# A change to a kernel

A Trainium2 kernel in raw Bass. Each change is traced through the code before it is run; then its result is given, and at the end why.

## The inputs

From the reference program:

~~~python
D_MODEL = 2048
BATCH = 1
SEQ = 256
DEPTH = 1
D_RNN = 2048
RNN_HEADS = 16
RNN_BLOCK = D_RNN // RNN_HEADS
CONV_WIDTH = 4
LRU_C = 8.0
MLA_HEADS = 16
Q_LORA = 512
KV_LORA = 512
QK_NOPE = 128
QK_ROPE = 64
V_HEAD = 128
ROPE_THETA = 10000.0
Q_BLOCK = 128
PEER_HEADS = 8
N_KEYS = 128
N_EXPERTS = N_KEYS * N_KEYS
D_KEY = 256
PEER_TOPK = 16
PEER_CHUNK = 128
DN_ALPHA = (2.0 * DEPTH) ** 0.25
DN_BETA = (8.0 * DEPTH) ** -0.25
LN_EPS = 1e-5
RMS_EPS = 1e-6
IN_WIDTHS = (D_RNN, D_RNN, Q_LORA, KV_LORA, QK_ROPE, D_MODEL, D_MODEL)
IN_COLS = sum(IN_WIDTHS)
IN_SPLITS = tuple(int(v) for v in np.cumsum(IN_WIDTHS)[:-1])
kernel_name = "hybrid_rglru_mla_peer_deepnorm_adaln"
~~~

The reference program's inputs, by name, type and shape:

~~~text
x: float32 [1, 256, 2048]
c: float32 [1, 2048]
positions: int32 [1, 256]
w_ada: float32 [1, 2048, 12288]
b_ada: float32 [1, 12288]
w_in: float32 [1, 2048, 9280]
conv_w: float32 [1, 4, 2048]
conv_b: float32 [1, 2048]
w_rg_a: float32 [1, 16, 128, 128]
b_rg_a: float32 [1, 2048]
w_rg_x: float32 [1, 16, 128, 128]
b_rg_x: float32 [1, 2048]
rg_lambda: float32 [1, 2048]
w_rnn_out: float32 [1, 2048, 2048]
q_norm_g: float32 [1, 512]
w_uq: float32 [1, 512, 3072]
kv_norm_g: float32 [1, 512]
w_ukv: float32 [1, 512, 4096]
w_mla_out: float32 [1, 2048, 2048]
w_o: float32 [1, 2048, 2048]
ln1_g: float32 [1, 2048]
ln1_b: float32 [1, 2048]
peer_wq: float32 [1, 2048, 2048]
peer_keys: float32 [1, 2, 128, 128]
peer_u: float32 [1, 16384, 2048]
peer_v: float32 [1, 16384, 2048]
ln2_g: float32 [1, 2048]
ln2_b: float32 [1, 2048]
~~~

## The kernel

This version passes the check below. Parts that the changes do not touch are left out, as marked.

~~~python
import math
from contextlib import ExitStack
import numpy as np
import concourse.bass as bass
from concourse import mybir
F32 = mybir.dt.float32
F32R = mybir.dt.float32r
U32 = mybir.dt.uint32
I32 = mybir.dt.int32
ALU = mybir.AluOpType
ACT = mybir.ActivationFunctionType
AX_X = mybir.AxisListType.X
P = 128
D = 2048
S = 256
NT = S // P
KT = D // P
# ... lines 18 to 28 left out
C_XR, C_GR, C_QC, C_KVC = 0, D, 2 * D, 2 * D + RANK
C_KR = C_KVC + RANK
C_GRNN = C_KR + ROPE
C_GMLA = C_GRNN + D
NORM_ROWS = ("ln1_g", "ln1_b", "ln2_b", "ln2_g")
UNIT = 2048
RING = 4
B_QC, B_KVC, B_XR, B_G, B_G2, B_RNN, B_MLA, B_O, B_WQ, B_END = 0, 1, 2, 10, 12, 18, 22, 26, 30, 34
ADA_UNITS = 2 * KT
SLOT_BASE = ADA_UNITS // RING - B_XR
# ... lines 39 to 66 left out
def layouts(a):
    w_in, w_ada = a["w_in"][0], a["w_ada"][0]
    first = w_ada[:, :2 * D].reshape(2, RING, 2, P, 2, 4, 512).transpose(5, 0, 1, 3, 2, 4, 6)
# ... lines 70 to 73 left out
    wide = range(0, D, 512)
# ... lines 75 to 96 left out
        self.eng, self.sem, self.base, self.n = eng, sem, 0, 0
# ... lines 98 to 109 left out
def build(nc, t, out):
    with ExitStack() as ctx:
        def sem(name):
            return ctx.enter_context(nc.semaphore(name))
        with nc.sbuf_tensor("front", [P, FRONT], F32) as front, nc.sbuf_tensor("arena", [P, ARENA], F32) as arena:
            pass
        split = {n: ctx.enter_context(nc.sbuf_tensor(f"split_{n}", [P, words], F32R)) for n, words in (
            ("ring", RING * UNIT), ("f0", 2 * D), ("between0", 2 * D), ("pada", 2 * D), ("ht", KT * S), ("w0", 4096), ("w1", 4096), ("between1", 2048),
            ("hg", KT * S), ("g0", KT * S), ("between2", KT * S), ("ot", KT * S))}
        ps = ctx.enter_context(nc.psum_tensor("ps", [P, 8, 512], F32))
        R_RING, R_MODS, R_PADA = 0, 8192, 16384
        R_HT, R_WORK, R_HG, R_G, R_OT, R_SM = 0, 4096, 14336, 18432, 26624, 30720
        def at(off, n):
            return arena[:, off:off + n]
# ... lines 124 to 132 left out
        ring = [infront(R_RING + UNIT * s, UNIT) for s in range(RING)]
        ring3 = [r.rearrange("p (t c) -> p t c", t=4) for r in ring]
        mods = [infront(R_MODS + D * i, D) for i in range(4)]
        pada = [infront(R_PADA + D * i, D) for i in range(2)]
        hT = at3(R_HT, KT, S)
        acc = at(R_G + KT * S, 2 * D).rearrange("p (j h c) -> p j h c", j=4, h=2)
        early_flat = [at(R_HG, D), at(R_HG + D, D), mods[0], pada[0], pada[1], mods[1]]
# ... lines 140 to 164 left out
        mv, rstd, shift = ([v[:, T, :] for T in range(NT)] for v in (mv2, rstd2, shift2.unsqueeze(2)))
# ... lines 166 to 172 left out
        W = R_WORK
# ... lines 174 to 176 left out
        uqr = at3(R_G, LT, HEADS * ROPE)
        o_qr, o_qrs = R_G + 4096, R_G + 6144
        vv = [at3(R_OT + S * h, NT, VH) for h in range(HEADS)]
# ... lines 180 to 192 left out
        krw = at3(R_OT, KT, 2 * ROPE)
        half_flat = [infront(R_MODS + 3 * D + 1024 * i, 1024) for i in range(2)]
        half_w = [w.rearrange("p (t c) -> p t c", t=4) for w in half_flat]
        ada_acc = at(W + 9216, 1024)
        ada_raw = [at(o, 1024) for o in (R_G + 6144, R_G + 7168, R_G + 2048)]
# ... lines 198 to 202 left out
        wg_flat = [at(R_G + 3072 + 512 * k, 512) for k in range(2)]
        wg = at(R_G + 3072, 1024).rearrange("p (g h c) -> p g h c", g=2, h=4)
        def quad(off, j):
            return infront(off + S * j, S)
        x1 = [at(W + D * i, D) for i in range(NT)]
        h2 = [at(W + 2 * D + D * i, D) for i in range(NT)]
        keysT = at3(W + 8448, 2, P)
        stage, cand, onehot = at(W + 9216, 2 * NK), at3(W + 9472, TOPK, TOPK), at3(W + 9728, 2 * TOPK, TOPK)
        tk = [R_SM + 2 + K_MASK]
        def tk_at(n):
            tk[0] += n
            assert tk[0] <= R_SM + 2 + K_ROT
            return at(tk[0] - n, n)
        tops, topi, topf = tk_at(2 * TOPK), tk_at(2 * TOPK).bitcast(U32), tk_at(2 * TOPK)
        best, bestj, ranki, rankf, keyf = tk_at(TOPK), tk_at(TOPK).bitcast(U32), tk_at(2 * TOPK).bitcast(U32), tk_at(2 * TOPK), tk_at(2 * TOPK)
        negbest, gexp, gsum, ginv = tk_at(1), tk_at(TOPK), tk_at(1), tk_at(1)
        wo_t = [at(R_OT + 1024 * b, 1024) for b in range(2)]
        S_HT, S_HG, S_OT, S_MIX = (
            (split[h][:, :], split[l][:, :], off) for h, l, off in (
                ("f0", "ht", R_HT), ("w1", "hg", R_HG), ("ht", "ot", R_OT), ("w1", "g0", R_G)))
        fresh = split["between0"]
        def head_high(i):
            if i % 2 == 0:
                return (split["g0"][:, 0:1024] if i < 26 else fresh[:, 1024:2048]), split["g0"][:, 1024:2048]
            return fresh[:, 3072:4096], (split["hg"][:, 3072:4096] if i < 26 else fresh[:, 0:1024])
        def by_tile(part):
            return part.rearrange("p (k s) -> p k s", k=KT)
        whi = [split["pada"][:, UNIT * i:UNIT * (i + 1)] for i in range(2)]
        wlo = [split["ring"][:, UNIT * i:UNIT * (i + 1)] for i in range(RING)]
        reused = [pada[1], mods[0], at(R_G, D), at(R_G + D, D)]
        wslot = ring + [pada[0]] + reused + [at(R_G + 3 * D, D), mods[3]] + reused + [pada[0]]
        wslot3 = [w.rearrange("p (t c) -> p t c", t=4) for w in wslot]
        ln_cols = colA[:, 0:2 * KT]
        g_col, b_col = colA[:, 32:32 + KT], colA[:, 48:48 + KT]
        ln1 = [at(R_HG, D), at(R_HG + D, D)]
        ln2 = [at(R_G + 2 * D, D), at(R_OT, D)]
        ln_t = at(R_OT + D, D)
        norm_rows = arena[0:4, R_G + 2 * D:R_G + 3 * D]
        zeros = colA
        zeros4 = zeros.unsqueeze(1).to_broadcast([P, 4, P])
        qT = [at3(R_G + KT * S + 1024 * i, 4, S) for i in range(2)]
        uslot = [at(R_HG, D), at(R_HG + D, D), mods[1], mods[2]] + ring
        vslot = [at(R_G + 3 * D, D)] + reused + [pada[0], at(R_HT, D), at(R_HT + D, D)]
        first_u = (0, 1, 2, 3, 4, 5, 6, 7, 0, 1, 2, 3, 4, 5, 6, 7)
        diag = [at(W + 8192 + P * i, P) for i in range(8)]
        in_cst, in_par, in_pos, in_xT, in_kr = (sem(n) for n in ("in_cst", "in_par", "in_pos", "in_xT", "in_kr"))
        in_ring = [sem(f"in_ring{i}") for i in range(RING)]
        in_head = [sem(f"in_head{i}") for i in range(2)]
        in_wg, in_x2, in_ln1, in_rows, in_keys = (sem(n) for n in ("in_wg", "in_x2", "in_ln1", "in_rows", "in_keys"))
        rows_need, rows_ok, ln2_rows_ok = (sem(n) for n in ("rows_need", "rows_ok", "ln2_rows_ok"))
        in_ln_cols = sem("in_ln_cols")
        in_wq = {u: sem(f"in_wq{u}") for u in (4, 5, 6, 7, 8, 9, 10, 15)}
        half_done, score0_done, half_ok, h2T1_out = (sem(n) for n in ("half_done", "score0_done", "half_ok", "h2T1_out"))
        in_early = [sem(f"in_early{i}") for i in range(6)]
        in_uv = sem("in_uv")
        halves_used = sem("halves_used")
        in_ada = [sem(f"in_ada{i}") for i in range(3)]
        in_ada2 = [sem(f"in_ada2_{i}") for i in range(4)]
        mod_used, col_ok = sem("mod_used"), sem("col_ok")
        in_u = [sem(f"in_u{i}") for i in range(8)]
        in_v = [sem(f"in_v{i}") for i in range(8)]
        dve_s, act_s, pool_s = sem("dve_self"), sem("act_self"), sem("pool_self")
        rope_ok = sem("rope_ok")
        pool_gate, dve_gate = sem("pool_gate"), sem("dve_gate")
        ada_used = sem("ada_used")
        sigc_ok, y_need, y_ok = (sem(n) for n in ("sigc_ok", "y_need", "y_ok"))
        r_ok, sin_ok = sem("angles_ok"), sem("sin_ok")
        acc_ok, modc_done, hT_ok = (sem(n) for n in ("acc_ok", "modc_done", "hT_ok"))
        unit_used, out_act, out_dve = (sem(n) for n in ("unit_used", "out_act", "out_dve"))
        kr_done, kr_out, krot_done, kr_ok = (sem(n) for n in ("kr_done", "kr_out", "krot_done", "kr_ok"))
        sq_ok, ssq_done, std_ok, lat_ok = (sem(n) for n in ("sq_ok", "ssq_done", "std_ok", "lat_ok"))
        in_uqr, q_done, q_out, q_rot, q_rotout = (sem(n) for n in ("in_uqr", "q_done", "q_out", "q_rot", "q_rotout"))
        h_qk, h_qkout, h_v, h_vout = (sem(f"h_{n}") for n in ("qk", "qkout", "v", "vout"))
        h_s, h_neg, h_exp, h_p, h_t, h_tout, h_o, h_oout = (sem(f"h_{n}") for n in ("s", "neg", "exp", "p", "t", "tout", "o", "oout"))
        xc_ok, gates_done, gates_out, tanh_ok, sqrt_ok, gelu_in, gelu_ok, hg_ok, in_gate_ok = (sem(n) for n in (
            "xc_ok", "gates_done", "gates_out", "tanh_ok", "sqrt_ok", "gelu_in", "gelu_ok", "hg_ok", "in_gate_ok"))
        mod_done, mod_ok, mix_ok, mix_t, mix_hi = (sem(n) for n in ("mod_done", "mod_ok", "mix_ok", "mix_t", "mix_hi"))
        var_ok, std1_ok, h2T_done, h2T_out = (sem(n) for n in ("var_ok", "std1_ok", "h2T_done", "h2T_out"))
        sc_done, sc_out, stage_ok, best_ok, gexp_ok, topk_ok, zero_ok = (sem(n) for n in (
            "sc_done", "sc_out", "stage_ok", "best_ok", "gexp_ok", "topk_ok", "zero_ok"))
        shift_ok, norm_ok, norm1_ok = sem("shift_ok"), sem("norm_ok"), sem("norm1_ok")
# ... lines 284 to 292 left out
        def _(sp):
            sp.dma_start(at(o_par, P + 24 + 6 * KT), t["par"]).then_inc(in_par, 16)
            def ada(j, i, first):
                for s in range(RING):
                    if not first:
                        sp.wait_ge(ada_used, i * 8 + (16 * j + 2 * (s - 3)))
                    sp.dma_start(ring[s], t["ada_first"][bass.ds(i * (RING * P) + (8 * j + s) * P, P), :]).then_inc(in_ring[s], 16)
# ... lines 300 to 303 left out
            for j in range(4):
                if j == 0:
                    ada(0, 0, True)
                    sp.dma_start(at(R_HT, KT * S), t["xT"]).then_inc(in_xT, 16)
                with sp.Fori(1 if j == 0 else 0, 2) as i:
                    ada(j, i, False)
                for c, b in enumerate((B_QC, B_KVC, B_XR)):
                    if j >= 2:
                        sp.wait_ge(unit_used, 3 * j - 5 + c)
# ... lines 313 to 316 left out
                if j == 0:
                    sp.dma_start(at(R_OT, KT * 2 * ROPE), t["w_kr"]).then_inc(in_kr, 16)
            def units(w, g, b):
                for s in range(RING):
                    sp.wait_ge(unit_used, b * RING + (s - 3))
                    sp.dma_start(ring[s], t[w][bass.ds(g * (RING * P) + s * P, P), :]).then_inc(in_ring[s], 16)
            sp.dma_start(at(R_G, LT * HEADS * ROPE), t["w_uqr"]).then_inc(in_uqr, 16)
            sp.wait_ge(ada_used, 2 * ADA_UNITS)
            for s in range(RING):
                sp.dma_start(ring[s][:, 0:1024], half_unit(1, s)).then_inc(in_ring[s], 16)
# ... lines 327 to 335 left out
            def unit_load(b, s):
                sp.wait_ge(unit_used, 4 * b + s - 3)
                sp.dma_start(ring[s], input_unit(b, s)).then_inc(in_ring[s], 16)
# ... lines 339 to 342 left out
            for s in range(RING):
# ... lines 344 to 359 left out
            for b in range(B_XR + 3 + HEADS // 2, B_RNN):
                for s in range(RING):
                    unit_load(b, s)
            with sp.Fori(0, 4) as g:
                units("w_rnn_out_u", g, g + B_RNN)
            sp.dma_start(at(W + 8448, 2 * NK), t["keysT"]).then_inc(in_keys, 16)
            with sp.Fori(0, 2) as g:
                units("w_mla_out_u", g, g + B_MLA)
            sp.wait_ge(mod_used, 8 * KT)
            sp.dma_start(at3(W, NT, D), t["x"][0].rearrange("(t p) c -> p t c", p=P)).then_inc(in_x2, 16)
            sp.dma_start(ln_cols, t["ln1_c"]).then_inc(in_ln_cols, 16)
            with sp.Fori(2, 4) as g:
                units("w_mla_out_u", g, g + B_MLA)
            sp.wait_ge(unit_used, 4 * (B_RNN + 4))
            for i, n in enumerate(("ln1_g", "ln1_b")):
                sp.dma_start(ln1[i], bass.AP(t[n].tensor, t[n].offset, [[0, P], [1, D]])).then_inc(in_ln1, 16)
            with sp.Fori(0, 4) as g:
                units("w_o_u", g, g + B_O)
            def query_weights(u, landed):
                sp.dma_start(wslot[u], t["peer_wq_u"][u * P:(u + 1) * P, :]).then_inc(landed, 16)
            sp.wait_ge(slo_ok, 16)
            query_weights(9, in_wq[9])
            sp.wait_ge(modc_done, 12)
            query_weights(10, in_wq[10])
            for s in range(RING):
                sp.wait_ge(unit_used, 4 * B_WQ + s - 3)
                query_weights(s, in_ring[s])
            for u in (4, 5, 7, 8):
                query_weights(u, in_wq[u])
            sp.wait_ge(out_dve, 14)
            query_weights(6, in_wq[6])
            sp.wait_ge(unit_used, 4 * B_WQ + 5)
            query_weights(15, in_wq[15])
            for s in range(RING):
                sp.wait_ge(unit_used, 4 * B_WQ + s + 6)
                query_weights(11 + s, in_wq[5 + s])
            sp.wait_ge(sc_done, 4)
            for i, n in enumerate(NORM_ROWS):
                sp.dma_start(norm_rows[i:i + 1, :], t[n]).then_inc(in_rows, 16)
            for T in range(NT):
                for c in range(4):
                    sp.wait_ge(ln2_ok, 4 * T + c + 1)
                    sp.dma_start(out[0, T * P:(T + 1) * P, c * 512:(c + 1) * 512], x1[T][:, c * 512:(c + 1) * 512]).then_inc(in_out, 16)
            sp.wait_ge(in_out, 64 * NT)
        @block.gpsimd
        def _(pool):
            me = Chain(pool, pool_s)
            pool.wait_ge(rope_ok, 1)
            for i in range(4 * KT):
                if i >= 3:
                    pool.wait_ge(mod_used, i - 2)
                pool.dma_start(ada_raw[i % 3], ada_v[:, i % KT:i % KT + 1, 2 * D + 1024 * (i // KT):2 * D + 1024 * (i // KT + 1)].rearrange("p t c -> p (t c)")
                               ).then_inc(in_ada[i % 3], 16)
            def ada_load(n, kt):
                pool.wait_ge(mod_used, n * KT + (4 * KT + kt - 3))
                pool.dma_start(ada_raw2[kt % 4], ada_v[:, kt:kt + 1, bass.ds(n * 1024 + 4 * D, 1024)].rearrange("p t c -> p (t c)")
                               ).then_inc(in_ada2[kt % 4], 16)
            pool.wait_ge(h_oout, HEADS)
# ... lines 418 to 420 left out
            for e in range(TOPK):
# ... lines 422 to 428 left out
                elif s >= 4:
                    pool.wait_ge(unit_used, 4 * B_WQ + s - 3)
                pool.indirect_dma_start(uslot[s], None, t["peer_u"][0], bass.IndirectOffsetOnAxis(arena[:, o_idx + e:o_idx + e + 1].bitcast(U32), 0)
                                        ).then_inc(in_u[s], 16)
            def index_group(ix, H, e):
                pool.sem_inc(pool_gate, 1)
                me.do(pool.tensor_copy(ix[:, e % 8:e % 8 + GROUP], arena[:, bass.ds(H * TOPK + (o_idx + e), GROUP)].bitcast(U32)))
                me.wait()
                pool.sem_inc(pool_gate, 1)
            def u_group(H, ahead, q):
                e = ahead * TOPK + q * GROUP
                if q == 0:
                    pool.wait_ge(topk_ok, H + (ahead + 1))
                pool.wait_ge(dots_done, H * TOPK + (e + GROUP))
                index_group(idxu, H, e)
                for s in range(e % 8, e % 8 + GROUP):
                    pool.indirect_dma_start(uslot[s], None, t["peer_u"][0], bass.IndirectOffsetOnAxis(idxu[:, s:s + 1], 0)).then_inc(in_u[s], 16)
            def v_group(H, q):
                e = q * GROUP
                pool.wait_ge(pv_done, H * TOPK + (e + GROUP))
                index_group(idxv, H, e)
                for s in range(e % 8, e % 8 + GROUP):
                    pool.indirect_dma_start(vslot[s], None, t["peer_v"][0], bass.IndirectOffsetOnAxis(idxv[:, s:s + 1], 0)).then_inc(in_v[s], 16)
            def first_v(s):
                pool.wait_ge(unit_used, 4 * B_WQ + (10, 12, 13, 14, 15, 16, 16, 16)[s])
                pool.indirect_dma_start(vslot[s], None, t["peer_v"][0], bass.IndirectOffsetOnAxis(arena[:, o_idx + s:o_idx + s + 1].bitcast(U32), 0)
                                        ).then_inc(in_v[s], 16)
            u_group(0, 1, 0)
            first_v(0)
            u_group(0, 1, 1)
            u_group(0, 1, 2)
            for s in (1, 2, 3):
                first_v(s)
            u_group(0, 1, 3)
            for s in (4, 5, 6, 7):
                first_v(s)
            for q in (2, 3):
                v_group(0, q)
            last = NT * PH - 1
            with pool.Fori(1, last - 2) as H:
                me.enter(H, 1, 2 * TOPK // GROUP)
                for q in range(TOPK // GROUP):
                    u_group(H, 1, q)
                    v_group(H, q)
            me.leave(last - 3)
            u_group(last - 1, 0, 0)
            v_group(last - 2, 0)
# ... lines 476 to 494 left out
            for u, v in ((12, 8), (13, None), (14, 9), (15, 10), (None, 11)):
                if u is not None:
                    one("peer_u", u, uslot, in_u)
                if v is not None:
                    pool.wait_ge(pv_done, last * TOPK + v + 1)
                    one("peer_v", v, vslot, in_v)
            v_group(last, 3)
        @block.tensor
        def _(pe):
# ... lines 504 to 506 left out
            def unit(b, s):
                o = psblock(b).rearrange("p b (h c) -> p (b h) c", h=2)
                pe.wait_ge(in_ring[s], 16 * (b + SLOT_BASE))
                w = ring[s][:, 0:1024].rearrange("p (t c) -> p t c", t=4)
# ... lines 511 to 514 left out
                last.then_inc(unit_used, 1)
# ... lines 516 to 529 left out
            def early_unit(j, c):
# ... lines 531 to 537 left out
                last.then_inc(unit_used, 1)
# ... lines 539 to 641 left out
            def head_unit(b, s):
# ... lines 643 to 661 left out
                last.then_inc(unit_used, 1)
# ... lines 663 to 689 left out
            def split_blocks(b0, src, evac, ready, first=0, rounds=2, between=None, behind=None):
                hi, lo = by_tile(src[0]), by_tile(src[1])
                with pe.Fori(first, rounds) as g:
                    for k2 in range(2):
# ... lines 694 to 697 left out
                        for s in range(RING):
# ... lines 699 to 710 left out
                            last.then_inc(unit_used, 1)
# ... lines 712 to 728 left out
            def attended_blocks(first, rounds, behind):
                split_blocks(B_MLA, S_OT, lambda g, k: pe.wait_ge(out_dve, g * 2 + (5 + k)),
                             first=first, rounds=rounds, ready=lambda s: pe.wait_ge(slo_ok, 12), behind=behind)
            def output_blocks(first, rounds, behind=None):
                split_blocks(B_O, S_MIX, lambda g, k: pe.wait_ge(out_dve, g * 2 + (9 + k)),
# ... lines 734 to 741 left out
            split_blocks(B_RNN, S_HG, lambda g, k: pe.wait_ge(out_dve, g * 2 + (1 + k)), ready=lambda s: pe.wait_ge(slo_ok, 8))
            modulation(1)
            def mixed_columns(j):
# ... lines 745 to 747 left out
                for a in range(4):
                    for T in range(NT):
                        last = pe.transpose(ps[:, 4 + 2 * (j % 2) + a // 2, a % 2 * S + T * P:a % 2 * S + (T + 1) * P],
                                            at(R_G + 1024 * j + 512 * T + P * a, P), ident)
# ... lines 752 to 760 left out
                    pe.wait_ge(mod_ok, 3)
                    mixed_columns(1)
                if k == 1 and s == 1:
                    mixed_columns(2)
            def behind_output(k, s):
                if k == 0 and s == 1:
                    mixed_columns(3)
            attended_blocks(0, 1, behind_first)
            attended_blocks(1, 2, behind_second)
            output_blocks(0, 1, behind_output)
            late_columns(6)
            output_blocks(1, 2)
            pe.wait_ge(in_keys, 16)
            pe.wait_ge(mod_ok, 3)
            pe.wait_ge(col_ok, 6)
            def normed_tile(c, T):
                pe.wait_ge(norm_ok if T == 0 else norm1_ok, c + 1)
                for a in range(4):
                    last = pe.transpose(ps[:, 4 + c, a * P:(a + 1) * P], x1[T][:, (4 * c + a) * P:(4 * c + a + 1) * P], ident)
                last.then_inc(h2T_done, 1)
            def query_unit(u, half=(0, 1, 2, 3), depth=(0, 1, 2, 3)):
                b, s = B_WQ + u // RING, u % RING
                o = psblock(b).rearrange("p b (h c) -> p (b h) c", h=2)
                if 11 <= u < 15:
                    pe.wait_ge(in_wq[u - 6], 32)
                elif u in in_wq:
                    pe.wait_ge(in_wq[u], 16)
                else:
                    pe.wait_ge(in_ring[s], 16 * (B_WQ + SLOT_BASE))
                for k in depth:
                    kt = 4 * s + k
                    for m in half:
                        last = mm(o[:, m, :], wslot3[u][:, k, m * P:(m + 1) * P], hT[:, kt, :], kt == 0 and m % 2 == 0, kt == KT - 1)
                return last
            def query_half(s, T):
                pe.wait_ge(h2T_out if T == 0 else h2T1_out, s + 1)
                for k in range(4):
                    kt = 4 * s + k
                    for m in range(2):
                        last = mm(ps[:, 0, m * S + T * P:m * S + (T + 1) * P], wslot3[s][:, k, m * P:(m + 1) * P], hT[:, kt, T * P:(T + 1) * P],
                                  kt == 0 and m == 0, kt == KT - 1)
                return last
            def scores(b):
                k = b % 2
                pe.wait_ge(out_act, B_RNN + 2 + b)
                pe.wait_ge(sc_out, 2 * b + 2)
                if b == 0:
# ... lines 808 to 814 left out
            pe.wait_ge(out_dve, 13)
            for s in range(RING):
                pe.wait_ge(*((in_ring[s], 16 * (B_WQ + SLOT_BASE))))
# ... lines 818 to 820 left out
            pe.wait_ge(out_dve, 14)
# ... lines 822 to 827 left out
            for s in range(RING):
                last = query_half(s, 1)
            last.then_inc(half_done, 1)
            query_unit(0, (2, 3)).then_inc(unit_used, 1)
            for s in range(1, RING):
                query_unit(s, (2, 3)).then_inc(unit_used, 1)
            for b in range(1, 4):
                pe.wait_ge(*((stage_ok, 1) if b == 1 else (out_act, B_RNN + b)))
                for s in range(RING):
                    query_unit(RING * b + s).then_inc(unit_used, 1)
# ... lines 838 to 841 left out
            def products(H, T, count=TOPK, end=False):
                for e in range(count):
# ... lines 844 to 846 left out
                    for j in range(4):
                        last = mm(ps[:, 4 * T + j, :], diag[q], vslot[q][:, j * 512:(j + 1) * 512], False, end and e == TOPK - 1)
                    last.then_inc(pv_done, 1)
            def last_products(H, T, count):
# ... lines 851 to 853 left out
                for j in range(4):
                    for e in range(TOPK - count, TOPK):
                        last = mm(ps[:, 4 * T + j, :], diag[e % 8], vslot[e % 8][:, j * 512:(j + 1) * 512], False, e == TOPK - 1)
# ... lines 857 to 886 left out
        def _(act):
# ... lines 888 to 895 left out
            A(lt[1], lt[0], ACT.Exp, scale=-1.0).then_inc(y_ok, 1)
            act.wait_ge(r_ok, 1)
            A(pt[3], pt[2], ACT.Sin).then_inc(sin_ok, 1)
            A(pt[4], pt[2], ACT.Sin, scale=0.5).then_inc(sin_ok, 1)
            def latent(b, off, bank):
                act.wait_ge(unit_used, 10 + b)
# ... lines 902 to 906 left out
            def channels_out(b, off, func=ACT.Copy):
                act.wait_ge(unit_used, 4 * (b + 1))
# ... lines 909 to 912 left out
            for i in range(2):
                act.wait_ge(ssq_done, i + 1)
                A(rs2[i], ps[:, 6 + i, 0:S], ACT.Sqrt, bias=eps_rms, scale=1.0 / RANK).then_inc(std_ok, 1)
# ... lines 916 to 920 left out
            def head_weight(i):
                b, s = B_SPLIT + i // RING, i % RING
# ... lines 923 to 925 left out
                else:
                    act.wait_ge(unit_used, 4 * b + s - 1 if i > 1 else 4 * B_XR + 5)
# ... lines 928 to 932 left out
                A(wh[0], ring[s][:, 0:1024], ACT.Copy)
                A(wh[1], ring[s][:, 1024:2048], ACT.Copy).then_inc(whi_ok, 1)
            head_weight(0)
            head_weight(1)
            act.wait_ge(unit_used, 4 * (B_XR + 2))
            A(infront(GR + 512, 512), ps[:, 3, :], ACT.Copy).then_inc(out_act, 1)
            def output(h):
                act.wait_ge(h_o, h + 1)
                A(at(R_OT + S * h, S), ps[:, 7, S:2 * S], ACT.Copy).then_inc(h_oout, 1)
# ... lines 942 to 952 left out
            def recurrence(g):
                for m in range(4):
                    me.do(A(quad(RR, m), quad(RR, m), ACT.Sigmoid, bias=ba_c[:, 4 * g + m:4 * g + m + 1]))
                for m in range(4):
                    last = A(quad(II, m), quad(II, m), ACT.Sigmoid, bias=bx_c[:, 4 * g + m:4 * g + m + 1])
                last.then_inc(in_gate_ok, 1)
                me.wait()
                for m in range(4):
                    last = A(quad(TP, m), quad(RR, m), ACT.Tanh, scale=sp4[:, 4 * g + m:4 * g + m + 1])
                last.then_inc(tanh_ok, 1)
                act.wait_ge(gelu_in, g + 1)
                A(at(GT, 1024), at(GT, 1024), ACT.Sigmoid, scale=GELU_S).then_inc(gelu_ok, 1)
                act.wait_ge(tanh_ok, g + 1)
                A(infront(TP, 1024), infront(TP, 1024), ACT.Sqrt).then_inc(sqrt_ok, 1)
                if g == 3:
                    act.wait_ge(unit_used, 4 * B_SPLIT + 26)
                for m in range(4):
                    last = A(at(R_HG + 1024 * g + S * m, S), quad(RR, m), ACT.Exp, scale=sigc[:, 4 * g + m:4 * g + m + 1])
                last.then_inc(decay_ok, 1)
            for h in range(HEADS):
# ... lines 973 to 981 left out
                A(at3(R_OT + S * (h - h % 2), 2, S)[:, :, h % 2 * VH:(h % 2 + 1) * VH], ps[:, 7, 0:2 * VH].rearrange("p (a c) -> p a c", a=2), ACT.Copy).then_inc(h_vout, 1)
# ... lines 983 to 992 left out
                A(sc[:, 0:P], sc[:, 0:P], ACT.Exp, bias=snm[:, 0:1], scale=SM_SCALE, accum_out=ssum[:, 0:1])
                A(sc[:, P:3 * P], sc[:, P:3 * P], ACT.Exp, bias=snm[:, 1:2], scale=SM_SCALE, accum_out=ssum[:, 1:2]).then_inc(h_exp, 1)
                if n == 0:
                    gate_out(g, 0)
                if n == 1:
                    channels_out(b, infront(XR, 1024)) if g < 3 else channels_out(b, at(R_G, 1024), ACT.Sigmoid)
                if n == 3:
                    channels_out(b, infront(GR + 1024 * ((g + 1) % 2), 1024)) if g < 3 else channels_out(b, at(R_G + 1024, 1024), ACT.Sigmoid)
# ... lines 1001 to 1005 left out
            def weight(g, b, s):
                act.wait_ge(in_ring[s], g * 32 + 16 * (b + SLOT_BASE))
                act.wait_ge(unit_used, g * 8 + (4 * b + s - 1))
                A(whi[s % 2], ring[s], ACT.Copy).then_inc(whi_ok, 1)
# ... lines 1010 to 1024 left out
            def branch_gate(g, b):
                k = b % 2
                act.wait_ge(unit_used, g * 8 + 4 * (b + 1))
                if b == B_G2:
                    act.wait_ge(mod_used, 4 * KT)
                A(arena[:, bass.ds(g * 2048 + (R_G + 2048 + 1024 * k), 1024)],
# ... lines 1031 to 1033 left out
            def modulation(ch):
                act.wait_ge(mod_done, ch + 1)
                A(mods[ch], ps[:, 4:8, :].rearrange("p b c -> p (b c)"), ACT.Copy).then_inc(mod_ok, 1)
# ... lines 1037 to 1043 left out
            def behind_first(k, s):
                if k == 0 and s == 1:
                    modulation(2)
                if k == 1 and s == 1:
                    mixed_high(0)
            def behind_second(k, s):
                if s == 1:
                    mixed_high(1 + k)
            def behind_output(k, s):
                if k == 0 and s == 1:
                    mixed_high(3)
            weights(B_MLA, rounds=1, behind=behind_first)
            weights(B_MLA, first=1, rounds=2, behind=behind_second)
            weights(B_O, rounds=1, behind=behind_output)
            for u in (2, 3, 4, 5, 6, 7):
                weight(0, B_O + 2 + u // RING, u % RING)
            def ln1_std(T):
                act.wait_ge(var_ok, T + 1)
                A(rstd[T][:, 0:1], mv[T][:, 1:2], ACT.Sqrt, bias=eps_ln).then_inc(std1_ok, 1)
            def norm(T, c, n):
                act.wait_ge(shift_ok, n)
                x = x1[T][:, 512 * c:512 * (c + 1)]
                A(x, x, ACT.Identity, bias=shift[T], scale=rstd[T][:, 1:2]).then_inc(norm_ok, 1)
            ln1_std(0)
            norm(0, 0, 1)
            norm(0, 1, 1)
            ln1_std(1)
            norm(0, 2, 1)
            norm(0, 3, 1)
            def stage_scores(H, ahead):
                A(stage, arena[:, bass.ds(H * (2 * NK) + (R_OT + ahead * 2 * NK), 2 * NK)], ACT.Copy).then_inc(stage_ok, 1)
            def gate_exp(H, ahead):
                act.wait_ge(best_ok, H + (ahead + 1))
                A(gexp, best, ACT.Exp, bias=negbest, accum_out=gsum).then_inc(gexp_ok, 1)
            def query(b):
                k = b % 2
                act.wait_ge(unit_used, 4 * (B_WQ + b + 1))
                if b >= 2:
                    act.wait_ge(sc_done, b - 1)
                A(at(R_G + KT * S + 1024 * k, 1024), ps[:, 2 * k:2 * k + 2, :].rearrange("p b c -> p (b c)"), ACT.Copy).then_inc(out_act, 1)
            def scores_out(b):
                act.wait_ge(sc_done, b + 1)
                for T in range(NT):
                    A(at(R_OT + D * T + 512 * b, 512), ps[:, 4 + 2 * (b % 2) + T, :], ACT.Copy).then_inc(sc_out, 1)
            def weigh(H, ahead, q):
                n, c0, c1 = ahead * (TOPK // GROUP) + q, q % 2 * GROUP, (q % 2 + 1) * GROUP
                act.wait_ge(z_ok, H * (TOPK // GROUP) + (n + 1))
                me.do(A(zs[:, c0:c1], zu[:, c0:c1], ACT.Sigmoid, scale=GELU_S))
                me.wait()
                for i in range(GROUP):
                    last = A(arena[:, bass.ds(H * TOPK + (o_gate + n * GROUP + i), 1)], zs[:, c0 + i:c0 + i + 1], ACT.Copy, scale=zg[:, c0 + i:c0 + i + 1])
                last.then_inc(a_ok, 1)
            def diagonals(H, q):
                act.wait_ge(a_ok, H * (TOPK // GROUP) + (q + 3))
                for i in range(GROUP):
                    e = q * GROUP + i
                    act.wait_ge(pv_done, H * TOPK + (e + 1))
                    A(diag[e % 8], ident, ACT.Copy, scale=arena[:, bass.ds(H * TOPK + (o_gate + e), 1)]).then_inc(diag_ok, 1)
# ... lines 1102 to 1108 left out
            for c in range(4):
                act.wait_ge(h2T_done, 4 + c + 1)
                for a in range(4):
                    kt = 4 * c + a
                    last = A(hT[:, kt, P:2 * P], ps[:, 4 + c, a * P:(a + 1) * P], ACT.Identity, bias=b_col[:, kt:kt + 1], scale=g_col[:, kt:kt + 1])
# ... lines 1114 to 1117 left out
            act.wait_ge(unit_used, 4 * (B_WQ + 1))
            A(at(R_G + KT * S + 512, 512), ps[:, 1, :], ACT.Copy).then_inc(out_act, 1)
# ... lines 1120 to 1157 left out
            def ln2_std(T):
                act.wait_ge(var_ok, T + 3)
                A(rstd[T][:, 0:1], mv[T][:, 1:2], ACT.Sqrt, bias=eps_ln).then_inc(std1_ok, 1)
# ... lines 1161 to 1194 left out
        def _(dve):
            me = Chain(dve, dve_s)
            V = dve
            TT, TS, STT = V.tensor_tensor, V.tensor_scalar, V.scalar_tensor_tensor
# ... lines 1199 to 1201 left out
            for o, n in ((KT, 2 * KT), (4 * KT, 2 * KT)):
                me.do(TS(modc[:, o:o + n], modc[:, o:o + n], 1.0, None, ALU.add))
# ... lines 1204 to 1206 left out
            def softplus():
                me.do(TS(lt[3], lam_c, -1.0, None, ALU.mult))
# ... lines 1209 to 1213 left out
                me.do(TS(lt[2], lt[1], 2.0, None, ALU.add))
# ... lines 1215 to 1221 left out
                me.do(TS(lt[4], lt[2], 1.0 / 19.0, None, ALU.mult))
# ... lines 1223 to 1227 left out
                me.do(TS(lt[3], lt[3], 0.0, 4.0, ALU.max, ALU.mult))
# ... lines 1229 to 1231 left out
                me.do(TS(sigc, sp4, -2.0, None, ALU.mult))
                me.wait()
            def angles():
# ... lines 1235 to 1237 left out
                me.do(TS(pt[1], pt[1], cst[:, K_INVF:K_INVF + 1], None, ALU.mult))
                me.wait()
                magic = 1.5 * 2.0 ** 23
                me.do(TS(pt[3], pt[1], 1.0 / (2.0 * math.pi), magic, ALU.mult, ALU.add))
                me.wait()
                me.do(TS(pt[3], pt[3], -magic, None, ALU.add))
# ... lines 1244 to 1252 left out
                me.do(TS(pt[2], pt[2], 3.1415925, -3.1415925, ALU.min, ALU.max))
                me.wait()
                dve.sem_inc(r_ok, 1)
            def sines():
# ... lines 1257 to 1260 left out
                me.do(TS(cosT, pt[4], -2.0, 1.0, ALU.mult, ALU.add))
            for j in range(4):
                part = at(R_G + KT * S + 1024 * j, 1024)
                for kt in range(KT):
                    i, s = kt // 8, kt // 2 % RING
                    if kt % 2 == 0:
                        dve.wait_ge(in_ring[s], j * 32 + 16 * (i + 1))
                    raw = ring[s][:, kt % 2 * 1024:(kt % 2 + 1) * 1024]
# ... lines 1269 to 1271 left out
                    else:
                        TS(part, raw, cact[:, 0:1], None, ALU.mult).then_inc(ada_used, 1)
# ... lines 1274 to 1280 left out
                for k in range(4):
                    h = at(R_HT + 1024 * j + S * k, S)
                    TS(h, h, sc1[:, k:k + 1], sh1[:, k:k + 1], ALU.mult, ALU.add).then_inc(hT_ok, 1)
# ... lines 1284 to 1305 left out
            def maxima(h):
# ... lines 1307 to 1314 left out
                TS(snm, smx, -SM_SCALE, None, ALU.mult).then_inc(h_neg, 1)
            def normalize(h):
# ... lines 1317 to 1319 left out
                me.do(TS(sc[:, 0:P], sc[:, 0:P], srec[:, 0:1], None, ALU.mult))
                TS(sc[:, P:3 * P], sc[:, P:3 * P], srec[:, 1:2], None, ALU.mult).then_inc(h_p, 1)
            for g in range(4):
                dve.wait_ge(q_rot, g + 1)
                x, xs = (at3(o + 512 * g, 2, S) for o in (o_qr, o_qrs))
                me.do(TT(x, x, cosT.unsqueeze(1).to_broadcast([P, 2, S]), ALU.mult))
                TT(xs, ps[:, 4 + g, :].rearrange("p (a s) -> p a s", a=2), sinT.unsqueeze(1).to_broadcast([P, 2, S]), ALU.mult).then_inc(q_rotout, 1)
# ... lines 1327 to 1331 left out
            def convolve(g):
                dve.wait_ge(out_act, 2 * g + B_XR + 1)
                xr = XR
                for m in range(4):
                    me.do(TS(quad(XC, m), quad(xr, m), conv_c[:, 48 + 4 * g + m:49 + 4 * g + m], convb_c[:, 4 * g + m:4 * g + m + 1], ALU.mult, ALU.add))
# ... lines 1337 to 1346 left out
            def gelu_argument(g):
# ... lines 1348 to 1351 left out
                me.do(TS(gt, gt, GELU_C, 1.0, ALU.mult, ALU.add))
# ... lines 1353 to 1375 left out
            def modulate(g, first, last):
                for kt in range(first, last):
# ... lines 1378 to 1382 left out
                    else:
                        TS(ada_acc, ada_raw[i % 3], cact[:, 0:1], None, ALU.mult).then_inc(mod_used, 1)
# ... lines 1385 to 1392 left out
            def low_channels(j):
                dve.wait_ge(unit_used, 4 * (B_XR + 1) + j + 1)
                low(S_HT, 1, j)
            def head_weight(i):
                s, wh = i % RING, head_high(i)
                dve.wait_ge(whi_ok, i + 1)
                for j in range(2):
                    part = slice(1024 * j, 1024 * (j + 1))
                    last = TT(wlo[s][:, part], ring[s][:, part], wh[j].bitcast(F32), ALU.subtract)
                last.then_inc(wlo_ok, 1)
            def weight(g, b, s):
                dve.wait_ge(whi_ok, g * 8 + (4 * (b - B_SPLIT) + s + 1))
                TT(wlo[s], ring[s], whi[s % 2].bitcast(F32), ALU.subtract).then_inc(wlo_ok, 1)
            def first_weight(s):
                dve.wait_ge(in_ring[s], 16 * (B_G2 + SLOT_BASE))
                V.tensor_copy(whi[s], ring[s]).then_inc(whi_ok, 1)
# ... lines 1409 to 1457 left out
            dve.wait_ge(unit_used, 4 * B_G2)
# ... lines 1459 to 1482 left out
            def chunk_rows(g, i):
                part = front[:, bass.ds(g * 1024 + o_acc2, 1024)]
                for kt in (2 * i, 2 * i + 1):
# ... lines 1486 to 1489 left out
                    else:
                        TS(part, ada_raw2[0], cact[:, 0:1], None, ALU.mult).then_inc(mod_used, 1)
# ... lines 1492 to 1497 left out
            dve.sem_inc(out_dve, 2)
# ... lines 1499 to 1504 left out
            def gT_at(k, g, j):
                return arena[:, bass.ds(g * 2048 + (R_G + 4096 * k + 1024 * j), 1024)]
            def gated(j, g, b):
                k = b % 2
                dve.wait_ge(unit_used, g * 8 + 4 * (b + 1))
                me.do(TT(gT_at(j, g, k), gT_at(j, g, k), ps[:, 2 * k:2 * k + 2, :].rearrange("p b c -> p (b c)"), ALU.mult))
                me.wait()
                dve.sem_inc(out_dve, 1)
# ... lines 1513 to 1530 left out
            def gated_out(g, b):
                k = b % 2
                dve.wait_ge(unit_used, g * 8 + 4 * (b + 1))
# ... lines 1534 to 1537 left out
                dve.sem_inc(out_dve, 1)
            def residual(g, b):
                k = b % 2
                for T in range(NT):
                    xs = arena[:, bass.ds(g * 1024 + (W + D * T + 512 * k), 512)]
                    me.do(STT(xs, xs, ALPHA, wo_t[k][:, T * 512:(T + 1) * 512], ALU.mult, ALU.add))
                me.wait()
                for T in range(NT):
                    me.do(V.bn_stats(arena[:, bass.ds(g * 12 + (o_bn[T] + 6 * k), 6)], arena[:, bass.ds(g * 1024 + (W + D * T + 512 * k), 512)]))
            def joined_affine(g, i):
                if i == 1:
                    mixed_low(3)
                if i == 2:
                    dve.wait_ge(in_ln1, 32)
                    dve.wait_ge(mod_ok, 3)
                    me.do(TT(ln_t, ln1[1], mods[2], ALU.mult))
                if i == 3:
                    me.wait()
                    me.do(TT(mods[1], mods[1], ln_t, ALU.add))
                if i == 5:
                    me.do(TT(mods[2], mods[2], ln1[0], ALU.mult))
# ... lines 1559 to 1574 left out
            def last_gate(T):
                me.do(TT(wo_t[1][:, T * 512:(T + 1) * 512], ps[:, 2 + T, :], mods[0][:, 1536:2048], ALU.mult))
                me.wait()
            def last_stats(T):
                xs = x1[T][:, 1536:2048]
                me.do(STT(xs, xs, ALPHA, wo_t[1][:, T * 512:(T + 1) * 512], ALU.mult, ALU.add))
                me.wait()
                me.do(V.bn_stats(bn6[T][:, 3, :], xs))
                me.wait()
                V.bn_aggr(mv[T], bn6[T][:, :, :]).then_inc(var_ok, 1)
            def last_scale(T):
                dve.wait_ge(std1_ok, T + 1)
                me.do(V.reciprocal(rstd[T][:, 1:2], rstd[T][:, 0:1]))
                me.wait()
                TS(shift[T], mv[T][:, 0:1], rstd[T][:, 1:2], -1.0, ALU.mult, ALU.mult).then_inc(shift_ok, 1)
            dve.wait_ge(unit_used, 4 * B_WQ)
            last_gate(0)
            last_stats(0)
            last_gate(1)
            dve.sem_inc(out_dve, 1)
            last_scale(0)
            last_stats(1)
            last_scale(1)
            dve.wait_ge(shift_ok, 2)
            for c in range(4):
                dve.wait_ge(h2T_done, c + 1)
                for a in range(4):
                    kt = 4 * c + a
                    last = TS(hT[:, kt, 0:P], ps[:, 4 + c, a * P:(a + 1) * P], g_col[:, kt:kt + 1], b_col[:, kt:kt + 1], ALU.mult, ALU.add)
                last.then_inc(h2T_out, 1)
            for c in range(4):
                xs = x1[1][:, 512 * c:512 * (c + 1)]
                TS(xs, xs, rstd[1][:, 1:2], shift[1], ALU.mult, ALU.add).then_inc(norm1_ok, 1)
            def topk(H):
                top_halves(H)
                top_pairs()
                experts(H)
                expert_gates(H)
            halves = [(stage[:, a * NK:(a + 1) * NK], tops[:, a * TOPK:(a + 1) * TOPK], topi[:, a * TOPK:(a + 1) * TOPK]) for a in range(2)]
            pairs = [(cand.rearrange("p a b -> p (a b)"), best, bestj)]
            def hold():
                me.wait()
                dve.sem_inc(dve_gate, 1)
            def top16(lots):
                for v, vo, io in lots:
                    me.do(V.max(vo[:, 0:8], v))
                hold()
                for v, vo, io in lots:
                    me.do(V.max_index(io[:, 0:8], vo[:, 0:8], v))
                hold()
                for v, vo, io in lots:
                    me.do(V.match_replace(v, vo[:, 0:8], v, -3.0e38))
                hold()
                for v, vo, io in lots:
                    me.do(V.max(vo[:, 8:16], v))
# ... lines 1630 to 1636 left out
            def top_pairs():
# ... lines 1638 to 1643 left out
                TS(negbest, best[:, 0:1], -1.0, None, ALU.mult).then_inc(best_ok, 1)
            def experts(H):
                me.wait()
                me.do(TS(ranki[:, 0:TOPK], bestj, 4, None, ALU.logical_shift_right))
                me.do(TS(ranki[:, TOPK:], bestj, 15, None, ALU.bitwise_and))
                me.wait()
                me.do(V.tensor_copy(rankf, ranki))
                me.wait()
                me.do(TT(onehot, rankf.unsqueeze(2).to_broadcast([P, 2 * TOPK, TOPK]),
                         cst[:, K_IOTA:K_IOTA + TOPK].unsqueeze(1).to_broadcast([P, 2 * TOPK, TOPK]), ALU.is_equal))
                me.wait()
                oh4 = onehot.rearrange("p (a k) c -> p a k c", a=2)
                me.do(TT(oh4, oh4, topf.rearrange("p (a c) -> p a c", a=2).unsqueeze(2).to_broadcast([P, 2, TOPK, TOPK]), ALU.mult))
                me.wait()
                me.do(V.tensor_reduce(keyf, onehot, AX_X, ALU.add))
                me.wait()
                STT(arena[:, bass.ds(H * TOPK + o_idx, TOPK)].bitcast(U32), keyf[:, 0:TOPK], float(NK), keyf[:, TOPK:], ALU.mult, ALU.add
                    ).then_inc(topk_ok, 1)
            def expert_gates(H):
                dve.wait_ge(gexp_ok, H + 1)
                me.do(V.reciprocal(ginv, gsum))
                me.wait()
                me.do(TS(arena[:, bass.ds(H * TOPK + o_gate, TOPK)], gexp, ginv, None, ALU.mult))
            def affine(T):
                me.do(TT(h2[T], x1[T], mods[2], ALU.mult))
                me.wait()
                me.do(TT(h2[T], h2[T], mods[1], ALU.add))
            affine(0)
            topk(0)
            affine(1)
            dve.wait_ge(h2T1_out, 4)
            V.memset(zeros, 0.0).then_inc(zero_ok, 1)
            me.wait()
            dve.sem_inc(dots_done, 2 * GROUP)
            def gelu_of(H, q):
                c0, c1 = q % 2 * GROUP, (q % 2 + 1) * GROUP
                dve.wait_ge(dots_done, H * TOPK + (q * GROUP + 3 * GROUP))
                z, u = zraw[:, c0:c1], zu[:, c0:c1]
                me.do(TT(u, z, z, ALU.mult))
                me.do(TT(zg[:, c0:c1], z, arena[:, bass.ds(H * TOPK + (o_gate + q * GROUP), GROUP)], ALU.mult))
                me.wait()
                me.do(TS(u, u, GELU_C, 1.0, ALU.mult, ALU.add))
                me.wait()
                TT(u, u, z, ALU.mult).then_inc(z_ok, 1)
            for e in range(TOPK):
                s, q = first_u[e], e // GROUP
                if e % GROUP == 0:
                    dve.wait_ge(a_ok, q + 1)
                dve.wait_ge(in_u[s], 16 * (first_u[:e + 1].count(s)))
                V.tensor_tensor_reduce(uslot[s], uslot[s], h2[0], 1.0, 0.0, ALU.mult, ALU.add, zraw[:, e % 8:e % 8 + 1]).then_inc(dots_done, 1)
                if e % GROUP == GROUP - 1:
                    gelu_of(0, q)
# ... lines 1696 to 1708 left out
            def normalized(T):
                dve.wait_ge(var_ok, T + 3)
                for c in range(4):
                    cs = slice(512 * c, 512 * (c + 1))
                    me.do(STT(x1[T][:, cs], x1[T][:, cs], mv[T][:, 0:1], ln2[0][:, cs], ALU.subtract, ALU.mult))
                    if c == 0:
                        dve.wait_ge(std1_ok, T + 3)
                        me.do(V.reciprocal(rstd[T][:, 1:2], rstd[T][:, 0:1]))
                    me.wait()
                    STT(x1[T][:, cs], x1[T][:, cs], rstd[T][:, 1:2], ln2[1][:, cs], ALU.mult, ALU.add).then_inc(ln2_ok, 1)
            def residual_of(T, cs):
                me.wait()
                me.do(STT(x1[T][:, cs], x1[T][:, cs], ALPHA, h2[T][:, cs], ALU.mult, ALU.add))
                me.wait()
                me.do(V.bn_stats(bn6[T][:, cs.start // 512, :], x1[T][:, cs]))
            def chunk(c):
                return slice(512 * c, 512 * (c + 1))
            def gated_sum(T, c):
                dve.wait_ge(y_done, 4 * T + c + 1)
                me.do(TT(h2[T][:, chunk(c)], ps[:, 4 * T + c, :], mods[3][:, chunk(c)], ALU.mult))
# ... lines 1729 to 1734 left out
            def norm_row(n, op):
                dve.wait_ge(rows_ok, n + 1)
                for T in range(NT):
                    me.do(TT(x1[T], x1[T], ps[:, 0:4, :].rearrange("p b c -> p (b c)"), op))
                me.wait()
                dve.sem_inc(rows_need, 1)
            def first_stats():
# ... lines 1742 to 1744 left out
                V.bn_aggr(mv[0], bn6[0][:, :, :]).then_inc(var_ok, 1)
# ... lines 1746 to 1769 left out
            V.bn_aggr(mv[1], bn6[1][:, :, :]).then_inc(var_ok, 1)
# ... lines 1771 to 1774 left out
def kernel(**inputs):
# ... lines 1776 to 1781 left out
    out = nc.dram_tensor("out_y", (1, S, D), F32, kind="ExternalOutput").ap()
# ... lines 1783 to 1785 left out
~~~

## The check

Each version is built for the chip and then run in the instruction-level simulator with its race detector on. The run must end, and the outputs must be finite and agree with the reference within bounds. A version can fail by a data race, a semaphore race, a deadlock, NaN or inf, wrong values, a read of memory that it has not written, or a refusal by the build. The simulator fills memory that was never written with NaN and refuses most reads of bytes that still belong to an earlier tile.

## Change 1, to the kernel above

~~~diff
--- before.py
+++ after.py
@@ -230,7 +230,7 @@
         whi = [split["pada"][:, UNIT * i:UNIT * (i + 1)] for i in range(2)]
         wlo = [split["ring"][:, UNIT * i:UNIT * (i + 1)] for i in range(RING)]
         reused = [pada[1], mods[0], at(R_G, D), at(R_G + D, D)]
-        wslot = ring + [pada[0]] + reused + [at(R_G + 3 * D, D), mods[3]] + reused + [pada[0]]
+        wslot = ring + [pada[0]] + reused + [at(R_G + 3 * D, D), mods[3], at(R_OT + D, D), at(R_OT, D), pada[1], mods[0], pada[0]]
         wslot3 = [w.rearrange("p (t c) -> p t c", t=4) for w in wslot]
         ln_cols = colA[:, 0:2 * KT]
         g_col, b_col = colA[:, 32:32 + KT], colA[:, 48:48 + KT]
@@ -242,7 +242,7 @@
         zeros4 = zeros.unsqueeze(1).to_broadcast([P, 4, P])
         qT = [at3(R_G + KT * S + 1024 * i, 4, S) for i in range(2)]
         uslot = [at(R_HG, D), at(R_HG + D, D), mods[1], mods[2]] + ring
-        vslot = [at(R_G + 3 * D, D)] + reused + [pada[0], at(R_HT, D), at(R_HT + D, D)]
+        vslot = [at(R_G, D), at(R_G + D, D), at(R_G + 3 * D, D), pada[1], mods[0], pada[0], at(R_HT, D), at(R_HT + D, D)]
         first_u = (0, 1, 2, 3, 4, 5, 6, 7, 0, 1, 2, 3, 4, 5, 6, 7)
         diag = [at(W + 8192 + P * i, P) for i in range(8)]
         in_cst, in_par, in_pos, in_xT, in_kr = (sem(n) for n in ("in_cst", "in_par", "in_pos", "in_xT", "in_kr"))
@@ -251,7 +251,7 @@
         in_wg, in_x2, in_ln1, in_rows, in_keys = (sem(n) for n in ("in_wg", "in_x2", "in_ln1", "in_rows", "in_keys"))
         rows_need, rows_ok, ln2_rows_ok = (sem(n) for n in ("rows_need", "rows_ok", "ln2_rows_ok"))
         in_ln_cols = sem("in_ln_cols")
-        in_wq = {u: sem(f"in_wq{u}") for u in (4, 5, 6, 7, 8, 9, 10, 15)}
+        in_wq = {u: sem(f"in_wq{u}") for u in (4, 5, 6, 7, 8, 9, 10, 11, 12, 15)}
         half_done, score0_done, half_ok, h2T1_out = (sem(n) for n in ("half_done", "score0_done", "half_ok", "h2T1_out"))
         in_early = [sem(f"in_early{i}") for i in range(6)]
         in_uv = sem("in_uv")
@@ -381,6 +381,8 @@
             query_weights(9, in_wq[9])
             sp.wait_ge(modc_done, 12)
             query_weights(10, in_wq[10])
+            sp.wait_ge(out_dve, 13)
+            query_weights(11, in_wq[11])
             for s in range(RING):
                 sp.wait_ge(unit_used, 4 * B_WQ + s - 3)
                 query_weights(s, in_ring[s])
@@ -388,11 +390,13 @@
                 query_weights(u, in_wq[u])
             sp.wait_ge(out_dve, 14)
             query_weights(6, in_wq[6])
+            sp.wait_ge(var_ok, 2)
+            query_weights(12, in_wq[12])
             sp.wait_ge(unit_used, 4 * B_WQ + 5)
             query_weights(15, in_wq[15])
-            for s in range(RING):
-                sp.wait_ge(unit_used, 4 * B_WQ + s + 6)
-                query_weights(11 + s, in_wq[5 + s])
+            for u in (13, 14):
+                sp.wait_ge(unit_used, 4 * B_WQ + u - 7)
+                query_weights(u, in_wq[u - 8])
             sp.wait_ge(sc_done, 4)
             for i, n in enumerate(NORM_ROWS):
                 sp.dma_start(norm_rows[i:i + 1, :], t[n]).then_inc(in_rows, 16)
@@ -450,7 +454,7 @@
                 for s in range(e % 8, e % 8 + GROUP):
                     pool.indirect_dma_start(vslot[s], None, t["peer_v"][0], bass.IndirectOffsetOnAxis(idxv[:, s:s + 1], 0)).then_inc(in_v[s], 16)
             def first_v(s):
-                pool.wait_ge(unit_used, 4 * B_WQ + (10, 12, 13, 14, 15, 16, 16, 16)[s])
+                pool.wait_ge(unit_used, 4 * B_WQ + (8, 9, 10, 14, 15, 16, 16, 16)[s])
                 pool.indirect_dma_start(vslot[s], None, t["peer_v"][0], bass.IndirectOffsetOnAxis(arena[:, o_idx + s:o_idx + s + 1].bitcast(U32), 0)
                                         ).then_inc(in_v[s], 16)
             u_group(0, 1, 0)
@@ -781,8 +785,8 @@
             def query_unit(u, half=(0, 1, 2, 3), depth=(0, 1, 2, 3)):
                 b, s = B_WQ + u // RING, u % RING
                 o = psblock(b).rearrange("p b (h c) -> p (b h) c", h=2)
-                if 11 <= u < 15:
-                    pe.wait_ge(in_wq[u - 6], 32)
+                if 13 <= u < 15:
+                    pe.wait_ge(in_wq[u - 8], 32)
                 elif u in in_wq:
                     pe.wait_ge(in_wq[u], 16)
                 else:
~~~

### Trace

1. The hunks in order.
- `wslot`: unit 11 moves from `pada[1]` to `at(R_OT + D, D)`, 12 from `mods[0]` to `at(R_OT, D)`, 13 from `at(R_G, D)` to `pada[1]`, 14 from `at(R_G + D, D)` to `mods[0]`. Unit 15 stays in `pada[0]`.
- `vslot`: slots 0..5 become R_G, R_G+D, R_G+3D, pada[1], mods[0], pada[0]. Slots 6 and 7 are unchanged.
- `in_wq` gains keys 11 and 12, so two semaphores are added.
- SP: unit 11 is loaded after `out_dve` 13, unit 12 after `var_ok` 2, and 13 and 14 in a short loop.
- Pool: the `first_v` thresholds become (8, 9, 10, 14, 15, 16, 16, 16).
- PE: `query_unit` takes 13 and 14 through `in_wq[u - 8]` at 32.

2. Semaphore counts for the query weights. Unit 13 waits `in_wq[5] >= 32`. Unit 5 gave 16 through `for u in (4, 5, 7, 8)`, and the loop `query_weights(u, in_wq[u - 8])` gives 16 more. Unit 14 uses `in_wq[6]`, with 16 from `query_weights(6, in_wq[6])` and 16 from the loop. Units 11 and 12 fall to `elif u in in_wq`, at 16 on fresh semaphores. Units 7 and 8 keep one load each. Can unit 5's and unit 13's completions mix on one semaphore? Unit 13's load waits for unit 5 to be used, and that needed the first full 16. The counts agree.

3. Reuse of slots by units 13 and 14. At u = 13 SP waits `unit_used` at 4*B_WQ + 6, so units 0..5 are consumed, and `pada[1]` held unit 5. At u = 14 it waits +7, so unit 6 in `mods[0]` is consumed. Both are correctly gated. Unit 15 still waits +5 for unit 4 in `pada[0]`.

4. The first V gathers. Slot 0 at R_G held unit 7 and waits for 8. Slot 1 at R_G+D held unit 8 and waits for 9. Slot 2 at R_G+3D held unit 9 and waits for 10. Slot 3 at `pada[1]` now holds unit 13 and waits for 14. Slot 4 at `mods[0]` holds unit 14 and waits for 15. Slot 5 at `pada[0]` holds unit 15 and waits for 16. Units 13 and 14 no longer use R_G or R_G+D, so nothing loads there afterwards. PE takes slots by index through `vslot[q]`, so renumbering is consistent. Slots 6 and 7, in R_HT, wait for all 16 units, after which `hT` is free.

5. Does SP's new order make a cycle? `out_dve` 13 comes from the gated outputs of the B_O blocks, whose units SP issued before `query_weights(9, ...)`. `var_ok` 2 comes from `last_stats(1)`, behind `unit_used` 4*B_WQ. That again needs only B_O. Units 0..10 of the query weights are needed by neither. No cycle appears. The two extra semaphores leave the printed total under the 256 on the core, of which some are reserved.

6. Earlier occupants of R_OT. `wo_t = [at(R_OT + 1024 * b, 1024) ...]` covers R_OT..R_OT+2047, which is exactly unit 12's slot. Its last reader is the `STT` in `last_stats(1)`, then `me.wait()`, `bn_stats`, another wait, and `bn_aggr(...).then_inc(var_ok, 1)`. The wait for 2 covers that. `ln_t = at(R_OT + D, D)` is read at `joined_affine` i == 3, and the DVE's later steps lead to `out_dve` 13. The attended low parts in `split["ot"]` were PE operands of the B_MLA blocks, consumed before B_O. The start of both loads looks covered, though a few lines of `joined_affine` are left out.

7. Later occupants of R_OT. `scores_out(b)` writes `at(R_OT + D * T + 512 * b, 512)` for T = 0 and 1.
- b = 0: R_OT+0..511 and R_OT+2048..2559.
- b = 1: R_OT+512..1023 and R_OT+2560..3071.
- b = 3: R_OT+1536..2047 and R_OT+3584..4095.
All of these lie inside the new slots of units 12 and 11. Row `t=0` of unit 12, its kt = 0 slice of 512 columns, is exactly the first range for T = 0.

8. Is `scores_out(0)` held until PE has used unit 12? Its only printed wait is `act.wait_ge(sc_done, b + 1)`, that is `sc_done` 1. Scores of block 0 need `out_act` B_RNN + 2, the evacuation of query block 0, and `sc_out` 2. None of that depends on units 11 or 12. Unit 12 is the first unit of block 3, consumed when `unit_used` reaches 4*B_WQ + 13. In `query(b)`, `if b >= 2: act.wait_ge(sc_done, b - 1)` makes Act's evacuation of block 2 wait for scores 0, and block 3's wait for scores 1. So `sc_done` 1 is produced before block 2's evacuation ends, and PE then runs unit 12 with no printed tie to Act's copy.

9. Could the call order protect it? PE's `scores` calls fall in lines 838 to 841 and Act's calls in 1120 to 1157, both left out. If PE issues scores 0 after block 1, Act can write over unit 11 as well as unit 12. If it issues scores 0 after block 2, unit 11 is safe by PE order, since the Trainium skill's TensorE page says matmuls complete in program order. Unit 12 is still exposed if PE issues it after scores 0, unless Act calls `scores_out(0)` late, say after `query(3)`. Such a late call would protect it.

10. Is that late call likely? Pool's `u_group(0, 1, 0)` waits `topk_ok` 2, so the second head's scores, read by `stage_scores` from R_OT + 256, must be there before `first_v(0)` is reached. The before-version gated that gather at unit count 10, a threshold with a purpose mainly if head 1's scores are written while the query blocks still run. An early `scores_out(0)` fits that structure. The old slots for units 11 and 12 did not touch the score area, so the passing code did not need the missing order.

11. How it would show. Unit 12's DMA is issued after `var_ok` 2, long before scores 0. Act's 512-column write then meets both that DMA (Act does not wait on `in_wq[12]`) and PE's read of `wslot3[12]`. Nothing printed orders either pair. The race detector would name this before any value is compared. If the order happened to be fixed the wrong way, the weights would be finite but replaced by scores, giving wrong values. The reverse damage, a late DMA over the scores, has the same cause.

12. Weighing. Counts, thresholds, the V slots and the start of the new loads all hold. The fault is the lifetime of units 11 and 12 in R_OT against the score writes of `scores_out`. No printed wait closes it, and only unseen call order could. The forecast is a data race between Act's score copy and the weights of unit 12, perhaps unit 11 too. Wrong values are second.

Verdict before the run: it fails with a data race (chance of passing: 17 in 100).

### Result

The version failed with a data race.

~~~text
RaceCondition: Single-core race (core 0)
WRITE(arena) without proper synchronization with prior op WRITE(arena) that updates in_wq12 to 16, but this WRITE only waited on in_wq12 >= 0. The prior op is SDMA packets on HWDGE queue of SP (qSPDynamicHW) engines 0,1,2,3,4,5,6,7,8,9,10,11,12,13,14,15 (#225 on engine 0).
Prior Instruction I-660 :  SP DMACopy wait:S[var_ok]>=2 out=[dt.float32@arena_set+26624:[[32520, 128], [1, 2048]]] in=[dt.float32@in_peer_wq_u_set+3145728:[[2048, 128], [1, 2048]]] queue=qSPDynamicHW mode=Copy oob_is_err=True cce_op=AluOpType.bypass single_packet=False ant_dge_precooked=True  update:S[in_wq12]+=16
Current Instruction I-8064 : ACT Activation wait:S[sc_done]>=1 out=[dt.float32@arena_set+26624:[[32520, 128], [1, 512]]] in=[dt.float32@ps_set+2048:[[4096, 128], [1, 512]], 0, 1, 0] func=ActivationFunctionType.Copy  update:S[sc_out]++1
~~~

## Trying a fix

Steps 7 to 12 found this fault: I-660 fills `wslot[12]` at arena+26624, `R_OT`, and I-8064 is `scores_out(0)` with T = 0, waiting only for `sc_done` 1. Unit 11's slot, at 28672, has the same slip. Holding score copy 0 for unit 12 would likely deadlock; other idle space must serve: unit 12 fits the columns of blocks 2 and 3, unit 11 reuses `pada[1]`.

~~~diff
--- before.py
+++ after.py
@@ -231,5 +231,5 @@
         wlo = [split["ring"][:, UNIT * i:UNIT * (i + 1)] for i in range(RING)]
         reused = [pada[1], mods[0], at(R_G, D), at(R_G + D, D)]
-        wslot = ring + [pada[0]] + reused + [at(R_G + 3 * D, D), mods[3], at(R_OT + D, D), at(R_OT, D), pada[1], mods[0], pada[0]]
+        wslot = ring + [pada[0]] + reused + [at(R_G + 3 * D, D), mods[3], pada[1], at(R_OT, 2 * D), mods[0], at(R_G, D), pada[0]]
         wslot3 = [w.rearrange("p (t c) -> p t c", t=4) for w in wslot]
         ln_cols = colA[:, 0:2 * KT]
@@ -243,5 +243,5 @@
         qT = [at3(R_G + KT * S + 1024 * i, 4, S) for i in range(2)]
         uslot = [at(R_HG, D), at(R_HG + D, D), mods[1], mods[2]] + ring
-        vslot = [at(R_G, D), at(R_G + D, D), at(R_G + 3 * D, D), pada[1], mods[0], pada[0], at(R_HT, D), at(R_HT + D, D)]
+        vslot = [at(R_G + D, D), at(R_G + 3 * D, D), pada[1], mods[0], at(R_G, D), pada[0], at(R_HT, D), at(R_HT + D, D)]
         first_u = (0, 1, 2, 3, 4, 5, 6, 7, 0, 1, 2, 3, 4, 5, 6, 7)
         diag = [at(W + 8192 + P * i, P) for i in range(8)]
@@ -382,6 +382,4 @@
             sp.wait_ge(modc_done, 12)
             query_weights(10, in_wq[10])
-            sp.wait_ge(out_dve, 13)
-            query_weights(11, in_wq[11])
             for s in range(RING):
                 sp.wait_ge(unit_used, 4 * B_WQ + s - 3)
@@ -392,9 +390,12 @@
             query_weights(6, in_wq[6])
             sp.wait_ge(var_ok, 2)
-            query_weights(12, in_wq[12])
+            for i in range(2):
+                sp.dma_start(wslot3[12][:, 2 * i + 1, :], t["peer_wq_u"][12 * P:13 * P, 1024 * i:1024 * (i + 1)]).then_inc(in_wq[12], 16)
             sp.wait_ge(unit_used, 4 * B_WQ + 5)
             query_weights(15, in_wq[15])
+            sp.wait_ge(unit_used, 4 * B_WQ + 6)
+            query_weights(11, in_wq[11])
             for u in (13, 14):
-                sp.wait_ge(unit_used, 4 * B_WQ + u - 7)
+                sp.wait_ge(unit_used, 4 * B_WQ + u - 6)
                 query_weights(u, in_wq[u - 8])
             sp.wait_ge(sc_done, 4)
@@ -455,5 +456,5 @@
                     pool.indirect_dma_start(vslot[s], None, t["peer_v"][0], bass.IndirectOffsetOnAxis(idxv[:, s:s + 1], 0)).then_inc(in_v[s], 16)
             def first_v(s):
-                pool.wait_ge(unit_used, 4 * B_WQ + (8, 9, 10, 14, 15, 16, 16, 16)[s])
+                pool.wait_ge(unit_used, 4 * B_WQ + (9, 10, 12, 14, 15, 16, 16, 16)[s])
                 pool.indirect_dma_start(vslot[s], None, t["peer_v"][0], bass.IndirectOffsetOnAxis(arena[:, o_idx + s:o_idx + s + 1].bitcast(U32), 0)
                                         ).then_inc(in_v[s], 16)
@@ -789,11 +790,12 @@
                     pe.wait_ge(in_wq[u - 8], 32)
                 elif u in in_wq:
-                    pe.wait_ge(in_wq[u], 16)
+                    pe.wait_ge(in_wq[u], 32 if u == 12 else 16)
                 else:
                     pe.wait_ge(in_ring[s], 16 * (B_WQ + SLOT_BASE))
                 for k in depth:
                     kt = 4 * s + k
+                    row, col = (k // 2 * 2 + 1, k % 2 * 512) if u == 12 else (k, 0)
                     for m in half:
-                        last = mm(o[:, m, :], wslot3[u][:, k, m * P:(m + 1) * P], hT[:, kt, :], kt == 0 and m % 2 == 0, kt == KT - 1)
+                        last = mm(o[:, m, :], wslot3[u][:, row, col + m * P:col + (m + 1) * P], hT[:, kt, :], kt == 0 and m % 2 == 0, kt == KT - 1)
                 return last
             def query_half(s, T):
@@ -1088,4 +1090,6 @@
             def scores_out(b):
                 act.wait_ge(sc_done, b + 1)
+                if b == 2:
+                    act.wait_ge(unit_used, 4 * B_WQ + 13)
                 for T in range(NT):
                     A(at(R_OT + D * T + 512 * b, 512), ps[:, 4 + 2 * (b % 2) + T, :], ACT.Copy).then_inc(sc_out, 1)
~~~

Unit 12 now occupies only offsets 1024..2047 and 3072..4095 of `R_OT`, written by score copies 2 and 3, and copy 2 waits for unit count 13. Units 11, 13 and 14 wait 6, 7 and 8 for units 5, 6 and 7; the V gathers follow at 12, 14 and 15. The two half loads give 32. Risks are an omitted user of these score columns or of the slot order; neither looks likely. Chance of passing: 82 in 100.

The patched version passed the check.

The run confirms the new layout: no race shows with unit 12 in the score columns of blocks 2 and 3 and unit 11 back in `pada[1]`. This cures the fault, though not run on a chip. Unit 11's early load is given up, and the first V gathers wait for 9, 10 and 12 instead of 8, 9 and 10. That holding copy 0 would deadlock is a guess at left-out calls. That unit 11's slot has the same slip was said too firmly: it too depends on left-out calls, and no message names that slot. The new layout also needs that no left-out line touches these score columns before copy 2; the printed lines do not show this, and only the run speaks for it. The wait for count 13 was not tested alone.

## Why change 1 failed

The message gives the first half of the rule: a write over bytes that a DMA writes must be ordered after its completion. The code gives the second half: here the write must also come after PE's last read of the weights. `sc_done` 1 carries neither. Before the change no query weights shared bytes with the scores, so the lines needed no such order.

A chip would very likely be harmed too (not run): even with the load landed, Act may overwrite slices that PE has still to read for block 3, and a late load would destroy scores. The Trainium skill's DMA page says that only the full 16 means landed.

The trace in hindsight. The forecast was right. Steps 7 and 8 decided it and hold: the ranges of `scores_out` against the slots of units 12 and 11, and the lone wait on `sc_done`.

Steps 9 and 10 rested on left-out call order, and step 10 guessed at the purpose of the threshold 10. The result settles that doubt for unit 12: the first score copy has no order after its load. Whether unit 11 also raced stays open, since the message does not name it and the patched version moves it away. Step 6 left a few lines of `joined_affine` unseen, and neither run showed a fault there.

To carry over. When a prefetch is moved into a buffer free of its earlier users, list the later writers of those bytes too, and check that each waits, directly or through the consumer, for the load and its last read.
